# A change to a kernel

A Trainium2 kernel in raw Bass. Each change is traced through the code before it is run; then its result is given, and at the end why.

## The inputs

From the reference program:

~~~python
D_MODEL = 1024
BATCH = 1
SEQ = 512
DEPTH = 1
GRID_W = 64
CTX_LEN = 256
EPS = 1e-6
NA_HEADS = 8
HEAD_DIM = 64
NA_WIDTH = NA_HEADS * HEAD_DIM
NA_ROWS = 8
NA_COLS = 16
ROPE_THETA = 10000.0
SSD_HEADS = 8
SSD_HEAD_DIM = 64
SSD_WIDTH = SSD_HEADS * SSD_HEAD_DIM
SSD_GROUPS = 2
SSD_STATE = 128
SSD_CONV = 3
SSD_CHUNK = 128
GN = SSD_GROUPS * SSD_STATE
XBC_WIDTH = SSD_WIDTH + 2 * GN
MIX_WIDTH = NA_WIDTH + SSD_WIDTH
IN_WIDTH = 3 * NA_WIDTH + SSD_WIDTH + XBC_WIDTH + 2 * SSD_HEADS
D_FF = 2816
FFN_CONV = 3
N_MIXERS = 2
ATT_Q_HEADS = 16
ATT_KV_HEADS = 4
ATT_GROUP = ATT_Q_HEADS // ATT_KV_HEADS
ATT_HEAD_DIM = 64
WINDOW = 128
ATT_BLOCK = 128
REL_BUCKETS = 32
REL_MAX_DIST = 128
RET_HEADS = 4
RET_QK_DIM = D_MODEL // RET_HEADS
RET_V_DIM = 2 * RET_QK_DIM
RET_CHUNK = 128
ROPE_BASE = 10000.0
FFN_HIDDEN = -(-8 * D_MODEL // (3 * 256)) * 256
_drawn_inputs = setup_inputs
def setup_inputs(seed=0):
    out = dict(first_inputs(seed))
    for name, value in second_inputs(seed + 1).items():
        if name != "x":
            out[name + "_2"] = value
    return out
def setup_inputs(seed=0):
    import zlib
    import numpy as np
    out = dict(_drawn_inputs(seed))
    spreads = {}
    factors = {'ctx': 17.372,
     'rpb': 7.085,
     'ssd_conv_b': 8.0,
     'ssd_d': 8.0,
     'ffn_conv_b': 8.0,
     'att_sink_2': 8.0,
     'mix_norm_pre_2': 4.493,
     'mix_norm_post_2': 3.291,
     'ffn_norm_pre_2': 3.019,
     'ffn_norm_post_2': 4.415,
     'c_ctx': 5.075}
    for name, (base, spread) in spreads.items():
        noise = np.random.default_rng([zlib.crc32(name.encode()), seed]).standard_normal(out[name].shape)
        drawn = base * np.exp(spread * noise) if base else spread * noise
        out[name] = __import__('jax').numpy.asarray(drawn.astype(out[name].dtype))
    for name, factor in factors.items():
        out[name] = (out[name] * factor).astype(out[name].dtype)
    return out
~~~

## The kernel

This version passes the check below. Parts that the changes do not touch are left out, as marked.

~~~python
from contextlib import ExitStack
import concourse.bass as bass
import numpy as np
from concourse import mybir
ALU = mybir.AluOpType
ACT = mybir.ActivationFunctionType
F32 = mybir.dt.float32
F32R = mybir.dt.float32r
AX_X = mybir.AxisListType.X
P = 128
D = 1024
DC = D // P
S = 512
CTX = 256
ROWS = 8
EPS = 1e-6
NA_HEADS = 8
# ... lines 18 to 23 left out
NEG = -1e30
BLK = 2048
# ... lines 26 to 39 stand in the diff
               ("ffnpost", 8), ("ssdnorm", 4), ("conv", 32), ("d", 4), ("fconv", 4 * FC), ("adab", 48),
               ("adab2", 48), ("cvec", 16), ("c2", 8), ("sink", 16), ("dtb", 16), ("alog", 16), ("relb", 16)]:
    PCOL[_n] = (_at, _w)
# ... lines 43 to 56 stand in the diff
A_XR, A_HID, A_ROW2, A_T, A_SQ = 0, 4096, 15360, 21504, 23552
A2_PT, A2_BIAS, A2_Q, A2_K, A2_PROB = 2048, 5120, 8192, 16384, 20480
# ... lines 59 to 61 left out
class Chain:
    def __init__(self, eng, sem):
        self.eng, self.sem, self.n, self.turn = eng, sem, 0, 0
    def __call__(self, ins):
        self.n += 1
        ins.then_inc(self.sem, 1)
        self.eng.wait_ge(self.sem, self.n + self.turn)
    def loop(self, i, per):
        self.turn, self.per, self.at = i * per, per, self.n
    def end(self, turns):
        assert self.n - self.at == self.per, (self.n - self.at, self.per)
        self.n, self.turn = self.at + self.per * turns, 0
def build(nc, T):
    es = ExitStack()
    with es:
        def sb(name, shape, dt=F32):
            return es.enter_context(nc.sbuf_tensor(name, shape, dt))
        def sem(name):
            return es.enter_context(nc.semaphore(name))
        ps = [es.enter_context(nc.psum_tensor(f"bank{i}", [P, 512], F32)) for i in range(8)]
        w_raw = [sb(f"w_raw{s}", [P, BLK]) for s in range(2)]
        w_hi = [sb(f"w_hi{s}", [P, BLK], F32R) for s in range(2)]
        w_lo = [sb(f"w_lo{s}", [P, BLK], F32R) for s in range(2)]
        h_hi = sb("h_hi", [P, DC, S], F32R)
        h_lo = sb("h_lo", [P, DC, S], F32R)
        ada = sb("ada_ring", [P, 2 * BLK])
        par = sb("params", [P, NPAR])
        con = sb("constants", [P, NCON])
        wdt = sb("w_dt", [P, DC * 16])
# ... lines 91 to 97 stand in the diff
        over = sb("arena_rounded", [P, 16384], F32R)
        sb("arena_end", [P, ARENA - A_OVER - 16384])
        def view(tensor, at, *dims):
            v = tensor[:, at:at + int(np.prod(dims))]
            if len(dims) == 2:
                return v.rearrange("p (a b) -> p a b", b=dims[1])
            if len(dims) == 3:
                return v.rearrange("p (a b c) -> p a b c", b=dims[1], c=dims[2])
            return v
        def view4(tensor, at, a, b, c):
            return tensor[:, at:at + a * b * c].rearrange("p (a b c) -> p a b c", b=b, c=c)
        def A(at, *dims):
            return view(arena, at, *dims)
        def par_(name, rows=P):
            return par[0:rows, PCOL[name][0]:PCOL[name][0] + PCOL[name][1]]
        def con_(name):
            return con[:, CCOL[name][0]:CCOL[name][0] + CCOL[name][1]]
# ... lines 115 to 120 stand in the diff
        mod2 = view(small, 104, 48)
        silu_c2, gain3, gain4 = view(small, 152, DC), view(small, 160, DC), view(small, 168, DC)
        post1, post2 = view(small, 176, DC), view(small, 184, DC)
        neg_max, row_sum, row_inv, sink_e = (view(small, 192 + 16 * k, 16) for k in range(4))
# ... lines 125 to 130 left out
        par_in, con_in, x_in, ctx_in, wdt_in, x_again, cs_in, con2_in = map(sem, (
            "par_in", "con_in", "x_in", "ctx_in", "wdt_in", "x_again", "cs_in", "con2_in"))
        raw_in = [sem(f"raw_in{s}") for s in range(2)]
        ada_in = [sem(f"ada_in{s}") for s in range(2)]
        row_in = [sem(f"row_in{s}") for s in range(4)]
        hi_done, lo_done = sem("hi_done"), sem("lo_done")
        half_used = sem("half_used")
        tile_free = sem("tile_free")
        rot_done = sem("rot_done")
        ctx_done, ctx_free = sem("ctx_done"), sem("ctx_free")
        silu_done, ada_used = sem("silu_done"), sem("ada_used")
        row_done, row_out, modt_done, mod_ready = sem("row_done"), sem("row_out"), sem("modt_done"), sem("mod_ready")
        dve_ch = sem("dve_chain")
        sq_done, sq_used, mean_done = sem("sq_done"), sem("sq_used"), sem("mean_done")
        xn_done, aff_done, h_low = sem("xn_done"), sem("aff_done"), sem("h_low")
        hctx_high, hctx_low = sem("hctx_high"), sem("hctx_low")
        tap_done, tap_silu = sem("tap_done"), sem("tap_silu")
        dt_done, dt_act, dt_dve = sem("dt_done"), sem("dt_act"), sem("dt_dve")
# ... lines 149 to 155 stand in the diff
        g_hi, g_split = sem("g_hi"), sem("g_split")
        out_done = sem("out_done")
        xrt_ps, xrt_out, prow_ps, prow_out = sem("xrt_ps"), sem("xrt_out"), sem("prow_ps"), sem("prow_out")
        o_done, o_sq, o_bias, o_root, o_inv, o_scaled = map(sem, ("o_done", "o_sq", "o_bias", "o_root", "o_inv", "o_scaled"))
        add_left, add_right, x_left, x_right, x_bias, x_root, x_inv, xn_left, xn_right = map(sem, (
            "add_left", "add_right", "x_left", "x_right", "x_bias", "x_root", "x_inv", "xn_left", "xn_right"))
        at1 = {n: sem(f"att1_{n}") for n in ("scores", "top", "nmax", "probs", "rinv", "norm", "ptr", "pt", "pv", "ohi", "olo")}
        at2 = {n: sem(f"att2_{n}") for n in ("scores", "nmax", "probs", "sinkin", "sinke", "rinv", "norm",
                                              "ptr", "pt_act", "pt_dve", "pv", "ohi", "olo")}
        sd = {n: sem(f"ssd_{n}") for n in ("tr", "tok", "cs", "col", "wend", "xw", "st", "stf", "cb", "cbf", "bc",
# ... lines 166 to 170 left out
        X, XR, HC = A(A_X, DC, S), A(A_XR, DC, S), A(A_HCTX, DC, CTX)
        row1, row2 = A(A_ROW1, 1024), A(A_ROW2, 1024)
        HID = A(A_HID, FC, S)
        q1, kT, kcT, vcT = A(A_QT, 4, S), A(A_KT, 4, S), A(A_KCT, 4, CTX), A(A_VCT, 4, CTX)
        xsT, xscT, bT, bcT, cT, zT = (A(A_XST, 4, S), A(A_XSCT, 4, CTX), A(A_BT, 2, S), A(A_BCT, 2, CTX),
# ... lines 176 to 183 stand in the diff
        aside = {b: (over[:, at:at + BLK], over[:, at + BLK:at + 2 * BLK]) for b, at in A_ASIDE.items()}
        def high_aside(act, b):
            act.wait_ge(raw_in[b % 2], 16 * (b // 2 + 1))
            nc.scalar.activation(aside[b][0], w_raw[b % 2][:], ACT.Copy).then_inc(hi_done, 1)
        def low_aside(pool, b):
            pool.wait_ge(hi_done, b + 1)
            for q in range(4):
                part = slice(q * 512, q * 512 + 512)
                last = nc.gpsimd.tensor_tensor(aside[b][1][:, part], w_raw[b % 2][:, part], aside[b][0][:, part], ALU.subtract)
            last.then_inc(lo_done, 1)
        def load_ada(eng, src, c, off=0):
            eng.wait_ge(ada_used, c - 1 + off)
            s = c % 2
            eng.dma_start(ada[:, s * BLK:(s + 1) * BLK], src).then_inc(ada_in[s], 16)
        def load_block(sp, b, off=0):
            if b >= 2 or not isinstance(off, int):
                sp.wait_ge(lo_done, (b - 1) + off)
            src = T["w"][bass.ds(b + off, 1)].rearrange("a p n -> p (a n)")
            sp.dma_start(w_raw[b % 2][:], src).then_inc(raw_in[b % 2], 16)
        def high(act, b, off=0, used=None):
            act.wait_ge(raw_in[b % 2], 16 * (b // 2 + 1) + off * 8)
            if b >= 2:
                act.wait_ge(half_used, 2 * (b - 1 if used is None else used) + 2 * off)
            nc.scalar.activation(w_hi[b % 2][:], w_raw[b % 2][:], ACT.Copy).then_inc(hi_done, 1)
        def low(pool, b, off=0, used=None):
            pool.wait_ge(hi_done, b + 1 + off)
            if b >= 2:
                pool.wait_ge(half_used, 2 * (b - 1 if used is None else used) + 2 * off)
            for q in range(4):
                part = slice(q * 512, q * 512 + 512)
                last = nc.gpsimd.tensor_tensor(w_lo[b % 2][:, part], w_raw[b % 2][:, part], w_hi[b % 2][:, part], ALU.subtract)
            last.then_inc(lo_done, 1)
# ... lines 216 to 263 left out
        def row_product(w, slot, k, t, h, start, stop):
            part, cols = slice(t * P, t * P + P), slice(512 * h, 512 * h + 512)
# ... lines 266 to 303 left out
        def mean(pe, r, buf, bank, n=S):
# ... lines 305 to 307 left out
                last = nc.tensor.matmul(ps[bank][:, t:t + 1], s[:, t * P:(t + 1) * P], con_("mean")[:, 0:1], start=True, stop=True)
# ... lines 309 to 312 left out
                nc.tensor.matmul(ps[bank][:, t:t + 1], buf[:, 2, t * P:(t + 1) * P], con_("mean")[:, 0:1], start=t == 0, stop=False)
# ... lines 314 to 316 left out
                last = nc.tensor.matmul(ps[bank][:, t:t + 1], buf[:, 1, t * P:(t + 1) * P], con_("mean")[:, 0:1], start=False, stop=t == 3)
# ... lines 318 to 320 left out
        def sqrt_table():
            nc.scalar.activation(warm, con_("eps"), ACT.Sqrt)
# ... lines 323 to 328 left out
        def spread(pe, r, bank, n=S, of=None):
            if of is None:
                pe.wait_ge(scale_done, r + 1)
            col = rcol[r] if of is None else of
# ... lines 333 to 335 left out
        def affine(act, m, gain, shift, xn, hb, aside=None, turned=None):
            for c in range(DC):
# ... lines 338 to 346 left out
                nc.scalar.activation(hb[:, c % 2, :], src, ACT.Identity, bias=shift(c),
                                     scale=gain(c)).then_inc(aff_done, 1)
# ... lines 349 to 374 left out
        wdt_ready, hctx_scaled, xr_done, v2_done, v2_free, mod2_ready, wdt_h = map(sem, (
# ... lines 376 to 397 left out
        NG = 16
        SCORE1, TURN1, WEIGH1 = (4, 5, 6, 0), (1, 2), (7, 3)
        prob1, pt1 = [A(at, 512) for at in A_PROB], [A(at, 4, 256) for at in A_PT]
# ... lines 401 to 411 stand in the diff
                        keys = kcT[rows, j, :] if part else tokens(kT[rows, j, :], KEY_COL[t], 32)
                        last = nc.tensor.matmul(bank[:, 256 * part:256 * part + 256], q1[rows, j, t * 128:(t + 1) * 128], keys,
                                                start=True, stop=True)
                        if part:
                            last.then_inc(s["scores"], 1)
            def turn(G, odd):
                u = 2 * G + odd
                pe.wait_ge(s["norm"], u + 1)
                if u >= 2:
                    pe.wait_ge(s["pt"], u - 1)
                else:
                    pe.wait_ge(tile_free, 22 + u)
                for kb in range(4):
                    part = slice(kb * 128, (kb + 1) * 128)
# ... lines 426 to 432 stand in the diff
                elif G == 1:
                    pe.wait_ge(tile_free, 24)
                for kb in range(4):
                    for odd in range(2):
                        head, half = slice(128 * j + 64 * odd, 128 * j + 64 * odd + 64), slice(128 * odd, 128 * odd + 128)
                        v = vkey[:, 2 * t + kb, head] if kb < 2 else vctx[:, kb - 2, head]
                        last = nc.tensor.matmul(ps[WEIGH1[G % 2]][64 * odd:64 * odd + 64, 0:128], v, pt1[G % 2][:, kb, half],
                                                start=kb == 0, stop=kb == 3)
                last.then_inc(s["pv"], 1)
# ... lines 442 to 455 stand in the diff
            s = at1
            def exp(G, odd):
                u = 2 * G + odd
                act.wait_ge(s["nmax"], u + 1)
                if u >= 4:
                    act.wait_ge(s["ptr"], u - 3)
                nc.scalar.activation(prob1[u % 4], ps[SCORE1[u % 4]][:, :], ACT.Exp, scale=-1.0, bias=neg_max[:, u % 16:u % 16 + 1],
                                     accum_out=row_sum[:, u % 16:u % 16 + 1]).then_inc(s["probs"], 1)
            def copy(G, odd):
# ... lines 465 to 471 stand in the diff
                                     ps[TURN1[u % 2]][:, :].rearrange("p (k q) -> p k q", k=4), ACT.Copy).then_inc(s["pt"], 1)
            def out_high(G):
                act.wait_ge(s["pv"], G + 1)
# ... lines 475 to 500 stand in the diff
                two = slice(2 * G % 16, 2 * G % 16 + 2)
                dve.wait_ge(s["probs"], 2 * G + 2)
                nc.vector.reciprocal(row_inv[:, two], row_sum[:, two]).then_inc(s["rinv"], 1)
            def out_low(G):
                dve.wait_ge(s["ohi"], G + 1)
# ... lines 506 to 532 stand in the diff
        prob2, pt2 = A(A2_PROB, 8, 384), view4(arena, A2_PT, 2, 3, 512)
        vt2, vtok2 = view(ada, 0, 2, 512), view4(ada, 1024, 4, 4, 64)
        SCORE2, O_AHEAD = (4, 5, 6), ((2, 0), (2, 1), (3, 0))
# ... lines 536 to 544 left out
        def attention2_pe(pe, ahead):
# ... lines 546 to 555 left out
            def turn(G, hq):
                g, t, lo, hi = span2(G)
                pe.wait_ge(s["norm"], 4 * G + hq + 1)
                if G == 0:
                    pe.wait_ge(tile_free, F_QKV + 9 + hq)
                else:
                    pe.wait_ge(*((s["pt_act"], 3 * G - 2 + hq) if hq < 3 else (s["pt_dve"], G)))
                for kb in range(hi - lo):
                    part = slice(kb * 128, (kb + 1) * 128)
                    last = nc.tensor.transpose(ps[hq][:, part], prob2[:, (4 * G + hq) % 8, part], ident)
                last.then_inc(s["ptr"], 1)
            def weigh(G):
                g, t, lo, hi = span2(G)
                pe.wait_ge(s["pt_act"], 3 * G + 3)
                pe.wait_ge(s["pt_dve"], G + 1)
                if G:
                    pe.wait_ge(s["olo"], G)
                for odd in range(2):
                    for kb in range(hi - lo):
                        last = nc.tensor.matmul(ps[7][64 * odd:64 * odd + 64, 0:256], vtok2[:, lo + kb, g, :],
                                                pt2[:, G % 2, kb, 256 * odd:256 * odd + 256], start=kb == 0, stop=kb == hi - lo - 1)
                last.then_inc(s["pv"], 1)
# ... lines 578 to 609 left out
        def attention2_act(act, ahead):
# ... lines 611 to 620 left out
            def copy(G, hq):
                g, t, lo, hi = span2(G)
                u = 4 * G + hq
                act.wait_ge(s["ptr"], u + 1)
                if G >= 2:
                    act.wait_ge(s["pv"], G - 1)
                n = hi - lo
                nc.scalar.activation(pt2[:, G % 2, 0:n, place2(hq):place2(hq) + 128],
                                     ps[hq][:, 0:128 * n].rearrange("p (k q) -> p k q", k=n), ACT.Copy).then_inc(s["pt_act"], 1)
# ... lines 630 to 667 left out
        def attention2_dve(dve, link, ahead):
# ... lines 669 to 685 left out
            def inverse(G, pair):
                two = pair_of(G, pair)
                dve.wait_ge(s["sinke"], 2 * G + pair + 1)
                link(nc.vector.tensor_tensor(row_sum[:, two], row_sum[:, two], sink_e[:, two], ALU.add))
                nc.vector.reciprocal(row_inv[:, two], row_sum[:, two]).then_inc(s["rinv"], 1)
            def out_low(G):
                dve.wait_ge(s["ohi"], G + 1)
                nc.vector.tensor_tensor(out2(G, h_lo), ps[7][:, 0:256].rearrange("p (a n) -> p a n", a=2), out2(G, h_hi), ALU.subtract)\
                    .then_inc(s["olo"], 1)
            def copy(G):
                g, t, lo, hi = span2(G)
                u, n = 4 * G + 3, hi - lo
                dve.wait_ge(s["ptr"], u + 1)
                if G >= 2:
                    dve.wait_ge(s["pv"], G - 1)
                nc.vector.tensor_copy(pt2[:, G % 2, 0:n, place2(3):place2(3) + 128],
                                      ps[3][:, 0:128 * n].rearrange("p (k q) -> p k q", k=n)).then_inc(s["pt_dve"], 1)
# ... lines 703 to 736 left out
        def attention2_pool(pool):
            s = at2
            for G in range(NG):
# ... lines 740 to 746 left out
                if G in (8, 9, 10, 11):
                    if G == 8:
                        pool.wait_ge(hi_done, B_O + 2)
                    part = slice((G - 8) * 512, (G - 8) * 512 + 512)
# ... lines 751 to 797 left out
        def ssd_pe(pe):
# ... lines 799 to 807 left out
            def sums(c):
# ... lines 809 to 814 left out
                for d in range(2):
# ... lines 816 to 818 left out
                    for h in range(HEADS):
                        col = dtok[:, c, 16 + 8 * d + h:17 + 8 * d + h]
# ... lines 821 to 845 left out
                    last = nc.tensor.matmul(ps[7][:, c:c + 1], y_sq[:, f, :], con_("mean512")[:, 0:1], start=f == 0, stop=f == 3)
# ... lines 847 to 905 left out
        def ssd_dve(dve, link):
# ... lines 907 to 920 left out
            def exponents(n):
# ... lines 922 to 934 left out
                for half in range(2):
                    col = cscol[:, d, c * 8 + 4 * half:c * 8 + 4 * half + 4].unsqueeze(2).to_broadcast([P, 4, 128])
# ... lines 937 to 975 left out
        def _(sp):
            sp.dma_start(par[:], T["par"]).then_inc(par_in, 16)
            for k in range(8):
                if k >= 4:
                    sp.wait_ge(ada_used, k - 3)
                sp.dma_start(row_slot[k % 4], T["ada1"][k]).then_inc(row_in[k % 4], 16)
                if k == 1:
                    sp.dma_start(con[:], T["con"]).then_inc(con_in, 16)
                    sp.dma_start(wdt[:], T["wdt"]).then_inc(wdt_in, 16)
                if k == 3:
                    sp.dma_start(X, T["x"].rearrange("p (c n) -> p c n", c=DC)).then_inc(x_in, 16)
                if k == 5:
                    sp.dma_start(HC, T["ctx"].rearrange("p (c n) -> p c n", c=DC)).then_inc(ctx_in, 16)
# ... lines 989 to 992 left out
            sp.dma_start(arena[:, A_COS:A_COS + 1024], T["cs"]).then_inc(cs_in, 16)
            sp.wait_ge(h_low, 8)
            sp.dma_start(arena[0:32, A_CON2:A_CON2 + 1024], T["con2"]).then_inc(con2_in, 16)
            load_block(sp, 2)
            load_block(sp, 3)
            sp.wait_ge(brow_sb, 1)
            sp.dma_start(brow_dram, brow).then_inc(brow_out, 16)
            for b in range(4, 12):
# ... lines 1001 to 1017 stand in the diff
            sp.dma_start(copies_dram, src).then_inc(copies_out, 16)
            sp.wait_ge(sd["y"], 4)
            sp.dma_start(XR, T["x"].rearrange("p (c n) -> p c n", c=DC)).then_inc(x_again, 16)
# ... lines 1021 to 1036 left out
            def load_bias2(g):
                src = bass.AP(tensor=copies_dram.tensor, offset=4 * g * 512 * P + P - 1, ap=[[511, P], [512 * P, 4], [1, 384]])
                sp.dma_start(b2[:, g % 2], src).then_inc(bias2_in[g % 2], 16)
# ... lines 1040 to 1046 left out
            for g in (2, 3):
                sp.wait_ge(at2["nmax"], 16 * (g - 1))
# ... lines 1049 to 1054 left out
            for t in range(4):
                sp.wait_ge(add_left, 4 + t + 1)
                sp.dma_start(T["out"][:, t, 0:512], XRT[:, t, 0:512]).then_inc(out_done, 16)
                sp.wait_ge(add_right, 4 + t + 1)
                sp.dma_start(T["out"][:, t, 512:D], XRT[:, t, 512:D]).then_inc(out_done, 16)
            sp.wait_ge(out_done, 16 * 8)
        @block.gpsimd
        def _(pool):
            def lows(b0, blocks):
                with pool.Fori(0, blocks // 2) as i:
                    low(pool, b0, 2 * i)
                    low(pool, b0 + 1, 2 * i)
# ... lines 1067 to 1078 stand in the diff
                    nc.gpsimd.tensor_copy(SQF[:, 2, :], SQF[:, 0, :]).then_inc(sqf_used, 1)
                else:
# ... lines 1081 to 1110 left out
        def _(pe):
# ... lines 1112 to 1170 left out
            def turn_group(k):
                if k >= 2:
                    pe.wait_ge(tr_out, k - 1)
                if k == 0:
                    pe.wait_ge(tile_free, 8)
# ... lines 1176 to 1178 left out
                if k == 12:
                    pe.wait_ge(dt_act, 1)
                if k == 16:
                    pe.wait_ge(tap_silu, TAPS_OF_BCT)
                for m, src in enumerate(TR[k][0]):
                    last = nc.tensor.transpose(ps[6 + k % 2][:, m * 128:(m + 1) * 128], src, ident)
                last.then_inc(tr_done, 1)
            def dt_products():
# ... lines 1187 to 1203 stand in the diff
                nc.tensor.matmul(ps[5][:, 0:48], trif, dtok[:, :, 16:24], start=True, stop=True)
                nc.tensor.matmul(ps[5][:, 48:96], trib, dtok[:, :, 24:32], start=True, stop=True)
                nc.tensor.matmul(ps[5][:, 96:192], ones, dtok[:, :, 16:32], start=True, stop=True).then_inc(sd["cs"], 1)
# ... lines 1207 to 1216 left out
            pe.wait_ge(tile_free, 20)
            pe.wait_ge(tr_out, N_TR)
            pe.wait_ge(sd["wend"], 2)
            attention1_pe(pe, range(1))
# ... lines 1221 to 1227 stand in the diff
                    for n in range(4):
                        pe.wait_ge(tile_free, f0 + n - 3 + 4 * i)
                        products(pe, b0 + n // 2, n % 2, ps[n], 2 * i)
            def last_turn(b, f):
                for n in (0, 1):
                    pe.wait_ge(tile_free, f + n - 3)
                    products(pe, b, n, ps[n])
                pe.wait_ge(tile_free, f)
                pe.wait_ge(lo_done, b + 2)
# ... lines 1237 to 1301 left out
                last = nc.tensor.matmul(ps[4][:, 4 + t:5 + t], SQF[:, 2, t * P:(t + 1) * P], con_("mean")[:, 0:1], start=True, stop=True)
# ... lines 1303 to 1431 left out
        def _(act):
# ... lines 1433 to 1445 left out
            nc.scalar.activation(final_eps, final_eps, ACT.Sqrt, bias=con_("eps")).then_inc(root_final, 1)
# ... lines 1447 to 1449 left out
            for j in range(4):
                last = nc.scalar.activation(A(A_ACC1, 2048)[0:2, j * 512:(j + 1) * 512], ps[j][0:2, :], ACT.Copy)
            last.then_inc(row_out, 1)
            root(act, 1, 5, CTX)
# ... lines 1454 to 1460 stand in the diff
                act.wait_ge(hctx_high, 2 * c + 1)
                nc.scalar.activation(HC[:, c, :], HC[:, c, :], ACT.Identity, bias=mod1[:, c, 1:2],
                                     scale=gain1[:, c, 1:2]).then_inc(hctx_high, 1)
            taps = 0
            for n, (kind, j) in enumerate(KINDS):
# ... lines 1466 to 1472 left out
                if kind in ("xs", "b", "c"):
# ... lines 1474 to 1477 left out
                    for dst, src, buf, made, summed in todo:
# ... lines 1479 to 1482 left out
                        nc.scalar.activation(buf, src, ACT.Identity, bias=conv[:, 3, m:m + 1],
                                             scale=conv[:, 1, m:m + 1]).then_inc(tap_done, 1)
                        act.wait_ge(summed, n + 1)
                        nc.scalar.activation(dst[:, j, :], buf, ACT.Silu).then_inc(tap_silu, 1)
                if kind == "v":
                    act.wait_ge(half_used, n + 1)
                    act.wait_ge(tile_free, n)
                    for t in range(4):
                        last = nc.scalar.activation(v_win[t][:, j, :].rearrange("p (r c) -> p r c", r=ROWS),
                                                    tokens(ps[n % 4][:, :], KEY_COL[t], 32), ACT.Copy)
# ... lines 1493 to 1500 stand in the diff
                    nc.scalar.activation(dt_col[1], dt_col[1], ACT.Exp).then_inc(dt_act, 1)
                    act.wait_ge(dt_dve, 3)
                    nc.scalar.activation(dt_col[3], dt_col[2], ACT.Ln).then_inc(dt_act, 1)
                if n == 23:
                    attention1_act(act, range(1, 2))
                if kind == "z":
                    act.wait_ge(half_used, n + 1)
                    act.wait_ge(tile_free, n)
                    nc.scalar.activation(zT[:, j, :], ps[n % 4][:, :], ACT.Silu).then_inc(tile_free, 1)
                if kind == "q":
                    act.wait_ge(half_used, n + 1)
                    act.wait_ge(tile_free, n - 1)
# ... lines 1513 to 1517 left out
                for k in TR_AFTER.get(n, ()):
# ... lines 1519 to 1521 left out
                    nc.scalar.activation(TR[k][1], ps[6 + k % 2][:, :], ACT.Copy).then_inc(tr_out, 1)
                if n % 2 and n < 23:
# ... lines 1524 to 1530 stand in the diff
                if kind == "q" and j == 2:
                    attention1_act(act, range(1))
            attention1_act(act, range(2, 4))
            high(act, B_OUT + 1)
            attention1_act(act, range(4, NG + 2))
            ssd_act(act)
            def gate(b0, f0, conv_taps, u, i=0):
                act.wait_ge(tile_free, f0 + 2 * u - 2 + 4 * i)
                act.wait_ge(half_used, 2 * b0 + 2 * u + 1 + 4 * i)
                buf, bank = HB2[:, u % 2, :], ps[2 * (u % 2)]
                if conv_taps:
                    j = 2 * i + u
                    nc.scalar.activation(buf, bank[:, :], ACT.Identity, bias=fconv[:, 3, bass.ds(j, 1)],
                                         scale=fconv[:, 1, bass.ds(j, 1)]).then_inc(tap_done, 1)
                    act.wait_ge(tile_free, f0 + 2 * u + 1 + 4 * i)
# ... lines 1546 to 1549 left out
            def glu(b0, f0, conv_taps, n):
# ... lines 1551 to 1554 left out
                for t in range(2):
                    act.wait_ge(low_chunks_read, n)
                    nc.scalar.activation(h_hi[:, 2 * t:2 * t + 2, :], HID[:, 2 * t:2 * t + 2, :], ACT.Copy).then_inc(g_hi, 1)
# ... lines 1558 to 1560 left out
            def down_act(b0, f_end, squares_of, blocks_after):
                act.wait_ge(tile_free, f_end)
# ... lines 1563 to 1583 left out
                high(act, b0 + 10)
                squares_of(3)
                squares_of(4)
                if blocks_after:
# ... lines 1588 to 1601 stand in the diff
            act.wait_ge(modb_ready, 1)
            affine(act, 1, lambda c: gain2[:, c:c + 1], lambda c: modb[:, 8 + c:9 + c], XN2, HB2)
# ... lines 1604 to 1617 left out
            def residual_root():
                act.wait_ge(res_mean, 1)
                nc.scalar.activation(res_col, ps[4][:, 4:8], ACT.Sqrt, bias=con_("eps")).then_inc(res_root, 1)
# ... lines 1621 to 1666 left out
            def y_statistic(q, t):
                squared = junk if q < 4 else junk_end
                for h in range(2):
                    act.wait_ge(o_done, 2 * q + h + 1)
                    col = 2 * t + h
# ... lines 1672 to 1674 left out
                nc.scalar.activation(y_inverse[:, t:t + 1], y_part[:, 2 * t + 1:2 * t + 2], ACT.Sqrt, bias=y_mean[:, t:t + 1],
                                     scale=1.0 / D).then_inc(o_root, 1)
            def x_statistic(t):
# ... lines 1678 to 1681 left out
                nc.scalar.activation(x_inverse[:, t:t + 1], x_part[:, 2 * t:2 * t + 1], ACT.Sqrt, bias=x_mean[:, t:t + 1],
                                     scale=1.0 / D).then_inc(x_root, 1)
# ... lines 1684 to 1710 left out
        def _(dve):
# ... lines 1712 to 1751 left out
            for c in range(DC):
                dve.wait_ge(aff_done, c + 1)
                nc.vector.tensor_tensor(h_lo[:, c, :], HB1[:, c % 2, :], h_hi[:, c, :], ALU.subtract).then_inc(h_low, 1)
                if c == 1:
                    dve.wait_ge(scale_out, 2)
                    nc.vector.tensor_tensor(HC, HC, ps[5][:, 0:CTX].unsqueeze(1).to_broadcast([P, DC, CTX]), ALU.mult).then_inc(hctx_scaled, 1)
# ... lines 1758 to 1760 left out
                    nc.vector.tensor_copy(row1[:, 512 * k:512 * k + 512], ps[2 + k][:, :]).then_inc(row1_out, 1)
            for c in range(0, DC, 2):
# ... lines 1763 to 1769 stand in the diff
                if turned is not None:
                    dve.wait_ge(rot_done, turned + 1)
                nc.vector.scalar_tensor_tensor(out=tmp[:, 0, :], in0=src[:, :], scalar=scale, in1=cosT, op0=ALU.mult, op1=ALU.mult)
                if turned is None:
# ... lines 1774 to 1778 left out
                    nc.vector.tensor_tensor(dst, tmp[:, 0, :], tmp[:, 1, :], ALU.add).then_inc(tile_free, 1)
# ... lines 1780 to 1783 left out
                nc.vector.tensor_tensor(dst.rearrange("p (t r c) -> p r t c", t=4, r=ROWS), one, two, ALU.add).then_inc(tile_free, 1)
            def dt_step(j):
                r = dt_col
                if j == 0:
# ... lines 1788 to 1791 left out
                    dve.wait_ge(dt_act, 3)
# ... lines 1793 to 1795 left out
                    nc.vector.tensor_tensor(r[1], r[1], r[3], ALU.subtract).then_inc(dt_dve, 1)
# ... lines 1797 to 1815 left out
            for n, (kind, j) in enumerate(KINDS):
# ... lines 1817 to 1857 left out
                if n == 20:
                    dve.wait_ge(sd["wend"], 2)
                    for d in range(2):
                        w = wend[:, d, :].rearrange("p (c h) -> p c h", c=6)
# ... lines 1862 to 1876 stand in the diff
            dve.wait_ge(scale_out, 3)
            normalise(dve, link, 1, XR, XN2, HB2, 4, gain2[:, 0:1], modb[:, 8:9])
            def hidden_low(n, chunk, slot):
# ... lines 1880 to 1882 left out
            def gated(u, i=0):
# ... lines 1884 to 1890 left out
                nc.vector.tensor_tensor(HID[:, bass.ds(j, 1), :].rearrange("p a n -> p (a n)"), buf, ps[bank + 1][:, :],
                                        ALU.mult).then_inc(tile_free, 1)
# ... lines 1893 to 2030 left out
def constants():
    i = np.arange(P)
    f32 = np.float32
# ... lines 2034 to 2040 stand in the diff
        start = np.clip(qc - NA_COLS // 2, 0, 64 - NA_COLS)
        kc = KEY_COL[t] + np.arange(32)
        window[VARIANT[t]] = (kc[None] >= start[:, None]) & (kc[None] < start[:, None] + NA_COLS)
    tok = np.arange(S)
# ... lines 2045 to 2054 left out
def kernel(**inputs):
# ... lines 2056 to 2077 left out
    wdt = w_in[:, DT_COL:].reshape(DC, P, 16).transpose(1, 0, 2).reshape(P, DC * 16)
# ... lines 2079 to 2106 left out
    rpb = np.stack([np.where(inside[v][:, None, None, :], rows[..., VAR_AT[v]:VAR_AT[v] + 32], f32(NEG)) for v in range(3)])
    rpb = rpb.reshape(3, 16, 15 * NA_HEADS * 32)
# ... lines 2109 to 2115 left out
    T = {k[:-5]: nc.dram_tensor(k, v.shape, mybir.dt.from_np(v.dtype), kind="ExternalInput").ap() for k, v in arrays.items()}
    T["out"] = nc.dram_tensor("out_dram", (P, 4, D), F32, kind="ExternalOutput").ap()
# ... lines 2118 to 2121 left out
~~~

## The check

Each version is built for the chip and then run in the instruction-level simulator with its race detector on. The run must end, and the outputs must be finite and agree with the reference within bounds. A version can fail by a data race, a semaphore race, a deadlock, NaN or inf, wrong values, a read of memory that it has not written, or a refusal by the build. The simulator fills memory that was never written with NaN and refuses most reads of bytes that still belong to an earlier tile.

## Change 1, to the kernel above

~~~diff
--- before.py
+++ after.py
@@ -26,14 +26,13 @@
 B_IN, B_OUT, B_UP, B_DOWN = 0, 12, 16, 38
 B_QKV, B_O, B_UP2, B_DOWN2, B_END = 49, 55, 59, 81, 92
 KINDS = [("k", j) for j in range(4)] + [("v", j) for j in range(4)] + [("xs", j) for j in range(4)] \
-    + [("b", 0), ("b", 1), ("c", 0), ("c", 1)] + [("z", j) for j in range(3)] + [("q", j) for j in range(4)] + [("z", 3)]
+    + [("b", 0), ("b", 1), ("c", 0), ("c", 1)] + [("z", j) for j in range(4)] + [("q", j) for j in range(4)]
 COLS = {"q": 0, "k": 512, "v": 1024, "z": 1536, "xs": 2048, "b": 2560, "c": 2816}
 N_CTX = 14
 DT_COL = 3072
 KEY_COL = [0, 8, 24, 32]
 VARIANT = [0, 1, 1, 2]
 VAR_AT = [16, 8, 0]
-VAR_SLOT = [0, 1, 0]
 WT = 48
 PCOL, _at = {}, 0
 for _n, _w in [("norm1", 8), ("norm2", 8), ("final", 8), ("mixpre", 8), ("mixpost", 8), ("ffnpre", 8),
@@ -43,14 +42,14 @@
     _at += _w
 NPAR = _at
 CCOL, _at = {}, 0
-for _n, _w in [("ident", 128), ("trif", 128), ("trib", 128), ("ones", 128), ("mean", 128), ("mean512", 128), ("eps", 1), ("epseps", 1)]:
+for _n, _w in [("ident", 128), ("trif", 128), ("trib", 128), ("ones", 128), ("mean", 128), ("mean512", 128), ("eps", 1), ("epseps", 1), ("sumtwo", 16)]:
     CCOL[_n] = (_at, _w)
     _at += _w
 NCON = _at
 ARENA = 28672
 A_HCTX, A_ACC1, A_VT, A_VCT, A_XSCT, A_BCT = 0, 2048, 6144, 8192, 9216, 10240
 A_KT, A_KCT, A_X, A_XST, A_BT, A_CT, A_COS, A_SIN, A_TMP = 10752, 12800, 13824, 17920, 19968, 20992, 22016, 22528, 23040
-A_QT, A_ZT, A_CON2, A_HCH = 13824, 25088, 17920, 13824
+A_QT, A_BIAS2, A_ZT, A_CON2, A_HCH = 13824, 15872, 25088, 17920, 13824
 A_VCTX, A_VKEY, A_DTRAW, A_XTOK, A_BTOK, A_ROW1 = 0, 2048, 1024, 6144, 27136, 27136
 A_PROB, A_PT = [9216, 9728, 10240, 1024], [23552, 22016]
 A_HIN, A_XW, A_STATE, A_XDT, A_CS, A_CB, A_E = 2048, [23040, 24576], 1024, 0, 10240, 14336, 22016
@@ -91,7 +90,7 @@
         small = sb("small", [P, 1024])
         cdec = sb("chunk_decay", [P, 96])
         ysq_buf = sb("y_squares", [P, S])
-        wdt_hi, wdt_lo = sb("w_dt_hi", [P, DC * 16], F32R), sb("w_dt_lo", [P, DC * 16], F32R)
+        wdt_hl = sb("w_dt_parts", [P, DC * 32], F32R)
         with nc.sbuf_tensor("arena", [P, ARENA], F32) as arena:
             pass
         sb("arena_start", [P, A_OVER])
@@ -115,6 +114,7 @@
         ident, trif, trib, ones = con_("ident"), con_("trif"), con_("trib"), con_("ones")
         conv = par_("conv").rearrange("p (t n) -> p t n", t=4)
         fconv = par_("fconv").rearrange("p (t n) -> p t n", t=4)
+        wdt_parts = view(wdt_hl, 0, DC, 32)
         silu_c, mod1, gain1 = view(small, 0, DC, 2), view(small, 16, 16, 2), view(small, 48, DC, 2)
         modb = view(small, 64, 32)
         gain2 = view(small, 96, DC)
@@ -149,7 +149,7 @@
         tr_done, tr_out = sem("tr_done"), sem("tr_out")
         row1_done, row1_out, modb_ready = sem("row1_done"), sem("row1_out"), sem("modb_ready")
         brow_done, brow_sb, brow_out, copies_out = sem("brow_done"), sem("brow_sb"), sem("brow_out"), sem("copies_out")
-        bias_in, bias2_in = [sem(f"bias_in{s}") for s in range(2)], [sem(f"bias2_in{s}") for s in range(2)]
+        bias_in, bias2_in = sem("bias_in"), [sem(f"bias2_in{s}") for s in range(2)]
         qk_high = sem("qk_high")
         down_free = sem("down_free")
         low_chunks_read = sem("low_chunks_read")
@@ -176,8 +176,9 @@
                                       A(A_CT, 2, S), A(A_ZT, 4, S))
         vkey, vctx, xtok, btok = A(A_VKEY, 8, 512), A(A_VCTX, 2, 512), A(A_XTOK, 6, 512), A(A_BTOK, 6, 256)
         cosT, sinT, tmp = A(A_COS, S), A(A_SIN, S), A(A_TMP, 4, 512)
-        bias_w = ada[:, :].rearrange("p (s r h c) -> p s r h c", s=2, h=NA_HEADS, r=8)
-        dtraw, dt_col = arena[0:16, A_DTRAW:A_DTRAW + S + CTX], [view(ysq_buf, 96 * k, 6, 16) for k in range(4)]
+        bias_tab = [ada[:, 0:BLK], ada[:, BLK:], A(A_BIAS2, BLK)]
+        bias_w = [v.rearrange("p (r h c) -> p r h c", h=NA_HEADS, r=8) for v in bias_tab]
+        dtraw, dt_col = arena[0:32, A_DTRAW:A_DTRAW + S + CTX], [view(ysq_buf, 96 * k, 6, 16) for k in range(4)]
         onehot, negrow, brow = (arena[0:32, A_CON2:A_CON2 + 512], arena[0:16, A_CON2 + 512:A_CON2 + 1024],
                                 arena[0:16, A_CON2 + 1024:A_CON2 + 1536])
         hc_hi, hc_lo = view(over, A_HCH - A_OVER, DC, CTX), view(over, A_HCH - A_OVER + DC * CTX, DC, CTX)
@@ -401,11 +402,11 @@
         def attention1_pe(pe, turns):
             s = at1
             def scores(G):
-                t, j = G // 4, G % 4
+                j, t = G // 4, G % 4
                 if G >= 2:
                     pe.wait_ge(s["probs"], 2 * G - 2)
-                else:
-                    pe.wait_ge(tile_free, 20 + G)
+                if t == 0:
+                    pe.wait_ge(tile_free, 21 + j)
                 for part in range(2):
                     for odd in range(2):
                         rows, bank = slice(64 * odd, 64 * odd + 64), ps[SCORE1[(2 * G + odd) % 4]]
@@ -426,7 +427,7 @@
                     last = nc.tensor.transpose(ps[TURN1[u % 2]][:, part], prob1[u % 4][:, part], ident)
                 last.then_inc(s["ptr"], 1)
             def weigh(G):
-                t, j = G // 4, G % 4
+                j, t = G // 4, G % 4
                 pe.wait_ge(s["pt"], 2 * G + 2)
                 if G >= 2:
                     pe.wait_ge(s["olo"], G - 1)
@@ -442,14 +443,13 @@
             for G in turns:
                 if G < NG:
                     scores(G)
-                if 1 <= G <= NG:
-                    turn(G - 1, 0)
                 if 2 <= G < NG + 2:
-                    weigh(G - 2)
-                if 1 <= G <= NG:
-                    turn(G - 1, 1)
+                    turn(G - 2, 0)
+                    turn(G - 2, 1)
+                if G >= 3:
+                    weigh(G - 3)
         def out1(G):
-            t, j = G // 4, G % 4
+            j, t = G // 4, G % 4
             hi, lo = (h[:, j:j + 1, :].rearrange("p a (r t c) -> p (a t) r c", r=ROWS, t=4)[:, t] for h in (h_hi, h_lo))
             return hi, lo, ps[WEIGH1[G % 2]][:, 0:128].rearrange("p (r c) -> p r c", r=ROWS)
         def attention1_act(act, turns):
@@ -465,7 +465,7 @@
                 u = 2 * G + odd
                 act.wait_ge(s["ptr"], u + 1)
                 if u == 0:
-                    act.wait_ge(tile_free, 23)
+                    act.wait_ge(tile_free, 24)
                 if G >= 2:
                     act.wait_ge(s["pv"], G - 1)
                 nc.scalar.activation(pt1[G % 2][:, :, 128 * odd:128 * odd + 128],
@@ -475,26 +475,27 @@
                 hi, lo, src = out1(G)
                 nc.scalar.activation(hi, src, ACT.Copy).then_inc(s["ohi"], 1)
             for G in turns:
+                if G == 2:
+                    copy(0, 0)
+                    copy(0, 1)
                 if G < NG:
                     exp(G, 0)
                     exp(G, 1)
-                if 1 <= G <= NG:
+                if 2 <= G <= NG:
                     copy(G - 1, 0)
                     copy(G - 1, 1)
-                if 2 <= G < NG + 2:
+                if G >= 2:
                     out_high(G - 2)
         def attention1_dve(dve, turns):
             s = at1
             def top(G, odd):
-                t, j, u = G // 4, G % 4, 2 * G + odd
+                j, t, u = G // 4, G % 4, 2 * G + odd
                 local = ps[SCORE1[u % 4]][:, 0:256].rearrange("p (r c) -> p r c", r=ROWS)
-                slot, col = VAR_SLOT[VARIANT[t]], slice(u % 16, u % 16 + 1)
+                col = slice(u % 16, u % 16 + 1)
                 dve.wait_ge(s["scores"], u + 1)
-                if u in (0, 8, 24):
-                    dve.wait_ge(bias_in[slot], 256 if u == 24 else 128)
                 nc.vector.tensor_reduce(ctx_top[:, col], ps[SCORE1[u % 4]][:, 256:512], AX_X, ALU.min).then_inc(s["top"], 1)
                 dve.wait_ge(s["top"], u + 1)
-                nc.vector.tensor_tensor_reduce(out=local, in0=local, in1=bias_w[:, slot, :, 2 * j + odd, :], scale=-1.0,
+                nc.vector.tensor_tensor_reduce(out=local, in0=local, in1=bias_w[VARIANT[t]][:, :, 2 * j + odd, :], scale=-1.0,
                                                scalar=ctx_top[:, col], op0=ALU.add, op1=ALU.min,
                                                accum_out=neg_max[:, col]).then_inc(s["nmax"], 1)
             def inverse(G):
@@ -506,27 +507,41 @@
                 hi, lo, src = out1(G)
                 nc.vector.tensor_tensor(lo, src, hi, ALU.subtract).then_inc(s["olo"], 1)
             for G in turns:
+                if 4 <= G < NG + 2:
+                    inverse(G - 2)
                 if G < NG:
                     top(G, 0)
                     top(G, 1)
-                if G in (5, 7, 9, 11):
-                    q = (G - 5) // 2
+                if G == 1:
+                    inverse(0)
+                    inverse(1)
+                if G in (7, 9, 11, 13):
+                    q = (G - 7) // 2
                     if q == 0:
                         dve.wait_ge(hi_done, B_OUT + 2)
+                    if q == 3:
+                        dve.wait_ge(lo_done, B_OUT + 1)
                     part = slice(q * 512, q * 512 + 512)
                     last = nc.vector.tensor_tensor(w_lo[1][:, part], w_raw[1][:, part], w_hi[1][:, part], ALU.subtract)
                     if q == 3:
                         last.then_inc(lo_done, 1)
-                if G < NG:
-                    inverse(G)
-                if G >= 3:
-                    out_low(G - 3)
+                if G >= 4:
+                    out_low(G - 4)
         def attention1_pool(pool):
             s = at1
             for u in range(2 * NG):
                 pool.wait_ge(s["rinv"], u // 2 + 1)
                 nc.gpsimd.tensor_scalar(prob1[u % 4], prob1[u % 4], row_inv[:, u % 16:u % 16 + 1], 1.0,
                                         ALU.mult, ALU.mult).then_inc(s["norm"], 1)
+                if u in (9, 13, 17, 21):
+                    q = (u - 9) // 4
+                    if q == 0:
+                        pool.wait_ge(hi_done, B_OUT + 1)
+                        pool.wait_ge(half_used, 2 * (B_OUT - 1))
+                    part = slice(q * 512, q * 512 + 512)
+                    last = nc.gpsimd.tensor_tensor(w_lo[0][:, part], w_raw[0][:, part], w_hi[0][:, part], ALU.subtract)
+                    if q == 3:
+                        last.then_inc(lo_done, 1)
         NG = 16
         q2, k2 = view(over, A2_Q - A_OVER, QH, 512), view4(over, A2_K - A_OVER, 4, 2, 512)
         b2 = view4(arena, A2_BIAS, 2, 4, 384)
@@ -1001,17 +1016,14 @@
                 load_block(sp, b)
             sp.wait_ge(ada_used, 24)
             def load_bias1(variant):
-                slot = VAR_SLOT[variant]
                 for r in range(ROWS):
-                    sp.dma_start(ada[16 * r:16 * r + 16, slot * BLK:(slot + 1) * BLK],
-                                 T["rpb"][variant][:, (7 - r) * NA_HEADS * 32:(15 - r) * NA_HEADS * 32]).then_inc(bias_in[slot], 16)
+                    sp.dma_start(bias_tab[variant][16 * r:16 * r + 16, :],
+                                 T["rpb"][variant][:, (7 - r) * NA_HEADS * 32:(15 - r) * NA_HEADS * 32]).then_inc(bias_in, 16)
             load_bias1(0)
             load_bias1(1)
-            for b in range(12, 14):
-                load_block(sp, b)
-            sp.wait_ge(at1["nmax"], 8)
+            sp.wait_ge(dt_done, 1)
             load_bias1(2)
-            for b in range(14, 16):
+            for b in range(12, 16):
                 load_block(sp, b)
             src = bass.AP(tensor=brow_dram.tensor, offset=0, ap=[[512, QH], [0, P], [1, 512]])
             sp.wait_ge(brow_out, 16)
@@ -1067,12 +1079,13 @@
             low(pool, 0)
             low(pool, 1)
             lows(2, 2)
-            lows(4, 4)
-            lows(8, B_OUT - 8)
-            low(pool, B_OUT)
+            lows(4, 6)
+            lows(10, B_OUT - 10)
             attention1_pool(pool)
             ssd_pool()
-            lows(B_OUT + 2, 32)
+            pool.wait_ge(lo_done, B_OUT + 3)
+            low(pool, B_OUT + 3)
+            lows(B_OUT + 4, 30)
             def plain_sum(f):
                 pool.wait_ge(sqf_done, f + 1)
                 if f == 0:
@@ -1187,17 +1200,18 @@
                 pe.wait_ge(wdt_ready, 1)
                 pe.wait_ge(tr_out, 12)
                 for k in range(DC):
-                    col = slice(16 * k, 16 * k + 16)
-                    for m, (w, x) in enumerate(((wdt_hi, h_hi), (wdt_hi, h_lo), (wdt_lo, h_hi))):
-                        nc.tensor.matmul(ps[6][0:16, :], w[:, col], x[:, k, :], start=k == 0 and m == 0, stop=k == DC - 1 and m == 2)
+                    for m, x in enumerate((h_hi, h_lo)):
+                        nc.tensor.matmul(ps[6][0:32, :], wdt_parts[:, k, :], x[:, k, :], start=k == 0 and m == 0, stop=k == DC - 1 and m == 1)
                 for k in range(DC):
-                    last = nc.tensor.matmul(ps[7][0:16, 0:CTX], wdt[:, 16 * k:16 * k + 16], HC[:, k, :], start=k == 0, stop=k == DC - 1)
+                    for m, x in enumerate((hc_hi, hc_lo)):
+                        last = nc.tensor.matmul(ps[7][0:32, 0:CTX], wdt_parts[:, k, :], x[:, k, :], start=k == 0 and m == 0,
+                                                stop=k == DC - 1 and m == 1)
                 last.then_inc(dt_done, 1)
             def turn_dt():
                 pe.wait_ge(dt_act, 1)
                 pe.wait_ge(ctx_free, N_CTX)
                 for c in range(6):
-                    last = nc.tensor.transpose(ps[4][:, 16 * c:16 * c + 16], dtraw[:, c * 128:(c + 1) * 128], ident[0:16, 0:16])
+                    last = nc.tensor.matmul(ps[4][:, 16 * c:16 * c + 16], dtraw[:, c * 128:(c + 1) * 128], con_("sumtwo")[0:32, :], start=True, stop=True)
                 last.then_inc(sd["tr"], 1)
             def dt_sums():
                 pe.wait_ge(sd["tok"], 1)
@@ -1221,7 +1235,7 @@
             w_in_tile(22, ctx=False)
             attention1_pe(pe, range(1, 2))
             w_in_tile(23, ctx=False)
-            attention1_pe(pe, range(2, NG + 2))
+            attention1_pe(pe, range(2, NG + 3))
             ssd_pe(pe)
             def tiles(b0, f0, turns):
                 with pe.Fori(0, turns) as i:
@@ -1454,7 +1468,7 @@
             act.wait_ge(mod_ready, 1)
             affine(act, 0, lambda c: gain1[:, c, 0:1], lambda c: mod1[:, c, 0:1], None, HB1)
             act.wait_ge(wdt_in, 16)
-            nc.scalar.activation(wdt_hi[:], wdt[:], ACT.Copy).then_inc(wdt_h, 1)
+            nc.scalar.activation(wdt_parts[:, :, 0:16], wdt[:].rearrange("p (k n) -> p k n", k=DC), ACT.Copy).then_inc(wdt_h, 1)
             act.wait_ge(hctx_scaled, 1)
             for c in range(DC):
                 nc.scalar.activation(hc_hi[:, c, :], HC[:, c, :], ACT.Identity, bias=mod1[:, c, 1:2], scale=gain1[:, c, 1:2]).then_inc(hctx_high, 1)
@@ -1493,8 +1507,8 @@
                     last.then_inc(tile_free, 1)
                 if kind == "z" and j == 0:
                     act.wait_ge(dt_done, 1)
-                    nc.scalar.activation(dtraw[:, 0:S], ps[6][0:16, :], ACT.Copy)
-                    nc.scalar.activation(dtraw[:, S:], ps[7][0:16, 0:CTX], ACT.Copy).then_inc(dt_act, 1)
+                    nc.scalar.activation(dtraw[:, 0:S], ps[6][0:32, :], ACT.Copy)
+                    nc.scalar.activation(dtraw[:, S:], ps[7][0:32, 0:CTX], ACT.Copy).then_inc(dt_act, 1)
                 if kind == "z" and j == 1:
                     nc.scalar.activation(neg_a, par_("alog"), ACT.Exp).then_inc(dt_act, 1)
                     act.wait_ge(dt_dve, 1)
@@ -1524,7 +1538,7 @@
                     high(act, n // 2 + 2)
                 if 5 <= n < 8:
                     load_ada(act, T["ada1"][2 * n + 2], 2 * n + 2)
-                if kind == "q" and j == 1:
+                if kind == "q" and j == 0:
                     act.wait_ge(sd["col"], 1)
                     nc.scalar.activation(wend, tmp48, ACT.Exp).then_inc(sd["wend"], 1)
                     nc.scalar.activation(cdec[:, :], ps[5][:, 96:192], ACT.Exp).then_inc(sd["wend"], 1)
@@ -1588,14 +1602,14 @@
                     high(act, b0 + 11)
                 for f in range(5, DC):
                     squares_of(f)
-            sqrt_table()
+            high(act, B_OUT + 2)
             for k in range(2):
                 act.wait_ge(row2_done, 1)
                 nc.scalar.activation(row2[:, 512 * k:512 * k + 512], ps[5 + k][:, :], ACT.Copy).then_inc(row2_out, 1)
             for n in range(8):
                 act.wait_ge(tile_free, F_OUT + n + 1)
                 squares(act, 2, n, XR[:, n, :], SQ2)
-                if n % 2 and n < 7:
+                if n in (3, 5):
                     high(act, B_OUT + n // 2 + 2)
             root(act, 2, 4)
             high(act, B_UP + 1)
@@ -1763,7 +1777,7 @@
                 dve.wait_ge(hctx_high, 2 * c + 4)
                 nc.vector.tensor_tensor(hc_lo[:, c:c + 2, :], HC[:, c:c + 2, :], hc_hi[:, c:c + 2, :], ALU.subtract).then_inc(hctx_low, 1)
             dve.wait_ge(wdt_h, 1)
-            nc.vector.tensor_tensor(wdt_lo[:], wdt[:], wdt_hi[:], ALU.subtract).then_inc(wdt_ready, 1)
+            nc.vector.tensor_tensor(wdt_parts[:, :, 16:32], wdt[:].rearrange("p (k n) -> p k n", k=DC), wdt_parts[:, :, 0:16], ALU.subtract).then_inc(wdt_ready, 1)
             dve.wait_ge(con2_in, 16)
             dve.wait_ge(cs_in, 16)
             def rope(src, dst, scale, turned=None):
@@ -1862,15 +1876,23 @@
                         last = nc.vector.tensor_tensor(w, w, dtok[:, :, 8 * d:8 * d + 8], ALU.mult)
                     last.then_inc(sd["wend"], 1)
                 if n == 21:
+                    dve.wait_ge(bias_in, 16 * 3 * ROWS)
                     attention1_dve(dve, range(1))
             dve.wait_ge(sd["wend"], 3)
-            attention1_dve(dve, range(2, NG + 3))
+            attention1_dve(dve, range(2, NG + 4))
             ssd_dve(dve, link)
             dve.wait_ge(x_again, 16)
-            for n in range(8):
+            def add_output(n):
                 dve.wait_ge(half_used, 2 * B_OUT + n + 1)
                 nc.vector.scalar_tensor_tensor(out=XR[:, n, :], in0=ps[n % 4][:, :], scalar=modb[:, n:n + 1], in1=XR[:, n, :],
                                                op0=ALU.mult, op1=ALU.add).then_inc(tile_free, 1)
+            add_output(0)
+            add_output(1)
+            dve.wait_ge(hi_done, B_OUT + 3)
+            nc.vector.tensor_tensor(w_lo[0][:], w_raw[0][:], w_hi[0][:], ALU.subtract).then_inc(lo_done, 1)
+            for n in range(8):
+                if n >= 2:
+                    add_output(n)
                 if n < DC - 1:
                     add_squares(dve, 2, n, SQ2)
             scale_of(dve, 2)
@@ -2034,7 +2056,8 @@
     trif = (i[:, None] <= i[None, :]).astype(f32)
     con = np.concatenate([np.eye(P, dtype=f32), trif, np.ascontiguousarray(trif.T), np.ones((P, P), f32),
                           np.full((P, P), 1.0 / D, f32), np.full((P, P), 1.0 / 512, f32),
-                          np.full((P, 1), EPS, f32), np.full((P, 1), EPS * EPS, f32)], axis=1)
+                          np.full((P, 1), EPS, f32), np.full((P, 1), EPS * EPS, f32),
+                          (i[:, None] % 16 == np.arange(16)[None, :]).astype(f32)], axis=1)
     window = np.zeros((3, 16, 32), bool)
     for t in range(4):
         qc = 16 * t + np.arange(16)
~~~

### Trace

1. The hunks in order.
 - KINDS: z3 moves to n=19, q0..q3 to n=20..23. VAR_SLOT goes.
 - The constant `sumtwo` (16 columns) is added. A_BIAS2=15872 is added.
 - `wdt_hi`/`wdt_lo` become `wdt_hl`, viewed as [P,8,32].
 - `bias_in` becomes one semaphore over three tables. `dtraw` grows to 32 partitions.
 - Attention 1 PE, ACT, DVE and Pool: (j,t) order, one more turn of delay, and new waits on tile_free. The split of block 12 moves into the Pool loop, and block 13's moves to G=7..13.
 - SP: `load_bias1(2)` comes after dt_done, then blocks 12..15.
 - Pool block schedule. `dt_products` and `turn_dt`. PE range to NG+3.
 - ACT: the two-part dt weights, 32-row copies, wend at q0, and high(14) in place of `sqrt_table()`.
 - DVE: low part of the dt weights, bias wait at n=21, range to NG+4, split of block 14 inside the output adds.
 - Host constant.

2. New order of tiles. Tile n uses ps[n%4]: n=20,21,22,23 give banks 0,1,2,3. Scores uses banks 4,5 for G=0 and 6,0 for G=1. Bank 0 is freed at tile_free 21, and `if t == 0: pe.wait_ge(tile_free, 21 + j)` waits 21 at G=0. Turn takes bank 1 at 22 and bank 2 at 23 (`22 + u`). Weigh(1) takes bank 3 at 24. At G=4, 8 and 12 the waits are 22, 23 and 24, exactly when q1, q2 and q3 exist. Every bank is covered.

3. Is the rope scratch overwritten early? pt1[0] is 23552..24575, inside tmp, and pt1[1] is cos/sin. The first copy waits tile_free 24, and q3 is n=23. That wait closes both.

4. wend was at q1 with n=20 and is now at q0 with n=20, so DVE's n==20 wait of 2 is met from the same turn. The act z3 at n=19 waits tile_free 19, met by z2 on the same engine.

5. Does the start deadlock? ACT now runs exp(0) at n=22 after its q2 work, while DVE runs top(0) at n=21. DVE no longer calls inverse(0) there; it comes at G=1. ACT at n=23 runs exp(1) before its q3 work. DVE's call for G=1 lies in left-out lines. If it precedes q3's rope, top(1) → exp(1) → inverse(1) → rope is acyclic; PE scores(1) is issued before tile 23. The order within that DVE turn is not printed, so nothing is charged.

6. Middle trips of attention.
 - ACT G=2: copy(0) needs ptr 1,2 from PE G=2, whose norm 1,2 needs rinv 1 from DVE G=1. exp(2) needs ptr 1,2. copy(1) needs ptr 3,4, issued in PE G=3 after scores(3), which waits probs 4. out_high(0) needs weigh(0), also PE G=3, with pt 2.
 - DVE G=4: inverse(2) needs probs 6, done at ACT G=2. PE G=4 turn(2) needs norm 5,6 and pt 3,4; both follow. out_low(0) needs ohi 1.
 - PE G=5: weigh(2) waits olo 1, given at DVE G=4. Turn(3) waits inverse(3), at the head of DVE G=5.
 - The pattern repeats.

7. Last trips. PE G=17 turns 15 and G=18 weighs 15. ACT G=16 copies 15 and G=17 does out_high(15). DVE G=17 does inverse(15) and G=19 out_low(15). Each of the 16 is done once. Rings: prob1 has four slots, guarded by ptr u-3; score banks by probs 2G-2; pt1 by pv G-1; weigh banks by olo G-1. row_sum has 16 columns, eight pairs, far above the delay of two.

8. Is h_hi overwritten while PE still reads it? out_high(0) waits pv 1; weigh(0) is issued after `w_in_tile(23)`, and the Trainium skill's tensor engine page says matmuls complete in program order. Covered.

9. Bias tables. Each is 8*8*32 = 2048 columns; 24 DMAs of 16 give 384 = 16*3*ROWS, and only the full total is waited for, so partial counts cannot mislead. Table 2 covers 15872..17919: q1 ends at 15872 and CON2 starts at 17920. It overlays hc_lo (13824+2048=15872). Readers are the context tiles n≤13 and `dt_products`. `sp.wait_ge(dt_done, 1)` covers dt and all earlier PE products. The call site of `dt_products` is left out; ACT takes dt_done at n=16, and it waits tr_out 12. A_CB at 14336 starts below table 2, and ssd follows attention on every queue; exp(15) waits the last nmax. Can SP stall? dt_done does not depend on blocks 12 and up.

10. dt arithmetic. `wdt_parts[:, k, :]` is [128,32] F32R with F32R movers, output 32 rows. Rows 0..15 are the high product and 16..31 the low product. `dtraw` as lhsT [32,128] times sumtwo [32,16] gives [128,16] and adds row r to r+16. The host matrix `i % 16 == arange(16)` is [128,16], matching the column width. The groups in bank 4 are each start and stop, on disjoint columns, so cleared bits lose no data. hc_hi is overwritten by q0 only at n=20, after dt_act. Weight order: ACT incs wdt_h, DVE waits 1, PE waits wdt_ready.

11. Space. Weights, h and ada are 98304 bytes, arena 114688, con 3144, small 4096, w_dt parts 1024 (as before), wdt 512, cdec 384, squares 2048, params about 1.5 KB: about 225700 of 229376 bytes. Growth is only 64 bytes. Nothing suggests that the passing kernel lacks them.

12. Block splits. Pool does 4..9, then 10,11. Block 12 at u=9,13,17,21 waits hi_done 13 and half_used 22; lo_done becomes 13. DVE waits 13 at G=13 before its increment to 14. Pool u=21 needs rinv 11, that is inverse(10) at DVE G=12: no cycle. w_lo[1] is free because high(13) waited half_used 24. load_block(14) waits 13 and load_block(15) waits 14, so each raw slot has been read. ACT high(12) at n=21 needs load_block(12), which waits lo_done 11, available.

13. Blocks 14 and 15. high(14) waits half_used 26; DVE's adds 0 and 1 wait 25 and 26, then hi_done 15, and the split gives lo_done 15. Pool waits 15, splits 15 to 16, then 16..45, the same end as before. ACT's loop drops n=1 and keeps 3 and 5 (blocks 15, 16). The full-width DVE subtract has SBUF operands at partition 0. Could row2 close a cycle, since ACT now waits half_used 26 before copying row2? Only if PE waited row2_out before output tiles 0 and 1; those PE lines are left out. If row2 follows tiles 2 and 3, high(14) has already been issued.

14. Removing `sqrt_table()` drops a warm-up; later Sqrt activations still name their function. add_squares(0) now follows add_output(1), and squares of 0 and 1 wait tile_free and earlier counts, not add_squares(0).

15. Weighing. No printed line leads to a failure. The riskiest new access is the DMA of bias table 2 over hc_lo, closed by `sp.wait_ge(dt_done, 1)`; next is high(14) before row2, whose partner lines are not printed. The forecast is a pass.

Verdict before the run: it passes the check (chance of passing: 77 in 100).

### Result

The version passed the check. It also gave the right result on a Trainium2 chip.

## Why change 1 passed

A near version failed with a data race:

~~~text
RaceCondition: Single-core race (core 0)
READ(ada_ring) without proper synchronization with prior op WRITE(ada_ring) that updates bias_in to 16, but this READ only waited on bias_in >= 0. The prior op is SDMA packets on HWDGE queue of SP (qSPDynamicHW) engines 0,1,2,3,4,5,6,7,8,9,10,11,12,13,14,15 (#30 on engine 0).
Prior Instruction I-101 :  SP DMACopy wait:S[ada_used]>=24 out=[dt.float32@ada_ring_set:[[4096, 16], [1, 2048]]] in=[dt.float32@rpb_dram_set+1792:[[3840, 16], [1, 2048]]] queue=qSPDynamicHW mode=Copy oob_is_err=True cce_op=AluOpType.bypass single_packet=False ant_dge_precooked=True  update:S[bias_in]+=16
[cut]
~~~

From that version to this one:

~~~diff
--- before.py
+++ after.py
@@ -1877,4 +1877,5 @@
                     last.then_inc(sd["wend"], 1)
                 if n == 21:
+                    dve.wait_ge(bias_in, 16 * 3 * ROWS)
                     attention1_dve(dve, range(1))
             dve.wait_ge(sd["wend"], 3)
~~~

The easiest place to break is the bias read in `top`. Each bias table arrives as eight DMAs, and `tensor_tensor_reduce` reads them through `bias_w[VARIANT[t]][:, :, 2 * j + odd, :]`.

The earlier kernel ordered this inside `top`, with `if u in (0, 8, 24):` and a wait on `bias_in[slot]`. The change deletes those waits, merges the semaphores and gives each variant its own table. One line replaces them, just before the first call of `attention1_dve`: `dve.wait_ge(bias_in, 16 * 3 * ROWS)`. Its value is 384, the sum of 24 DMAs of 16. A shared counter is safe here because only the full total is waited for. No table is reloaded during attention 1, so every later turn on that queue is covered too.

The near version lacks only that line. Its message names DMA I-101, a write to `ada_ring` from `rpb_dram_set+1792`, and a read that waited on `bias_in >= 0`. The offset 1792 is 7·256, so the DMA is the r = 0 strip of a table. The reader is likely the first `tensor_tensor_reduce` of `top`.

The deciding rule is the Trainium skill's DMA page: data has landed only once the full increment has arrived. The code and the message supply the pair.

The third table cannot stall this wait: its last wait is for `dt_done` 1, which ACT waits for at n = 16, and the earlier ones on SP, up to `lo_done` 10 and `ada_used` 24, need nothing that DVE does after it.

The trace in hindsight. The forecast was right. Step 9 decided it: 24 DMAs of 16 give 384, and only the full total is waited for. It neither quotes the DVE wait nor says that the three waits in `top` were deleted; the place, n = 21, stands only in step 1. Step 5 left the DVE order for G = 1 open, step 9 the call site of `dt_products`, and step 13 the PE order around `row2`. The pass shows that none of the three stops this run or races in it. Step 11 inferred fit from the passing kernel, and the build accepted it.

To carry over. When a change merges per-slot DMA semaphores into one and removes the waits at each use, check that one wait for the full sum of all increments stands on the reading engine before its first read, and that the last DMA counted needs nothing behind that wait.
